# A change to a kernel

A Trainium2 kernel in raw Bass. Each change is traced through the code before it is run; then its result is given, and at the end why.

## The inputs

From the reference program:

~~~python
D_MODEL = 2048
BATCH = 1
SEQ = 256
DEPTH = 2
N_MEM = 256
EPS = 1e-6
N_EVEN = (DEPTH + 1) // 2
N_ODD = DEPTH // 2
SB_HEADS = 4
SB_HEAD_DIM = 256
SB_WIDTH = SB_HEADS * SB_HEAD_DIM
SB_BLOCK = 128
SB_MASK_VALUE = -1e4
POOL_WINDOWS = (2, 4, 8, 16)
POOL_GROUPS = len(POOL_WINDOWS)
POOL_WIDTH = D_MODEL - SB_WIDTH
POOL_GROUP_DIM = POOL_WIDTH // POOL_GROUPS
EVEN_IN = 3 * SB_WIDTH + POOL_WIDTH
GLA_HEADS = 4
GLA_KEY_DIM = D_MODEL // 2
GLA_VAL_DIM = D_MODEL
GLA_HK = GLA_KEY_DIM // GLA_HEADS
GLA_HV = GLA_VAL_DIM // GLA_HEADS
GLA_GATE_RANK = 16
GLA_GATE_NORMALIZER = 16.0
GLA_CHUNK = 64
ODD_IN = 2 * GLA_KEY_DIM + 2 * GLA_VAL_DIM + GLA_GATE_RANK
X_HEADS = 4
X_HEAD_DIM = D_MODEL // X_HEADS
D_FF = -(-8 * D_MODEL // (3 * 256)) * 256
kernel_name = "stickbreak_pool_gla_hybrid_trunk"
F32 = jnp.float32
_drawn_inputs = setup_inputs
def setup_inputs(seed: int = 0) -> dict:
    key = jax.random.key(seed)
    ks = jax.random.split(key, 20)
    def nrm(k, shape, fan_in):
        return jax.random.normal(k, shape, F32) * (fan_in ** -0.5)
    D = D_MODEL
    return {
        "x": jax.random.normal(ks[0], (BATCH, SEQ, D), F32),
        "mem": jax.random.normal(ks[1], (BATCH, N_MEM, D), F32),
        "norms": 1.0 + 0.1 * jax.random.normal(ks[2], (DEPTH, 6, D), F32),
        "mem_norm": 1.0 + 0.1 * jax.random.normal(ks[3], (D,), F32),
        "even_w_in": nrm(ks[4], (N_EVEN, D, EVEN_IN), D),
        "pool_w": nrm(ks[5], (N_EVEN, POOL_GROUPS, POOL_GROUP_DIM, POOL_GROUP_DIM), POOL_GROUP_DIM),
        "pool_scale": 1.0 + 0.1 * jax.random.normal(ks[6], (N_EVEN, POOL_WIDTH), F32),
        "even_w_out": nrm(ks[7], (N_EVEN, D, D), D),
        "odd_w_in": nrm(ks[8], (N_ODD, D, ODD_IN), D),
        "gla_gate_w": nrm(ks[9], (N_ODD, GLA_GATE_RANK, GLA_KEY_DIM), GLA_GATE_RANK),
        "gla_gate_b": 0.1 * jax.random.normal(ks[10], (N_ODD, GLA_KEY_DIM), F32),
        "gla_gnorm": 1.0 + 0.1 * jax.random.normal(ks[11], (N_ODD, GLA_HV), F32),
        "odd_w_out": nrm(ks[12], (N_ODD, GLA_VAL_DIM, D), GLA_VAL_DIM),
        "xattn_wq": nrm(ks[13], (DEPTH, D, D), D),
        "xattn_wk": nrm(ks[14], (DEPTH, D, D), D),
        "xattn_wv": nrm(ks[15], (DEPTH, D, D), D),
        "xattn_wo": nrm(ks[16], (DEPTH, D, D), D),
        "ffn_w_gate": nrm(ks[17], (DEPTH, D, D_FF), D),
        "ffn_w_up": nrm(ks[18], (DEPTH, D, D_FF), D),
        "ffn_w_down": nrm(ks[19], (DEPTH, D_FF, D), D_FF),
    }
def setup_inputs(seed=0):
    import zlib
    import numpy as np
    out = dict(_drawn_inputs(seed))
    spreads = {}
    factors = {}
    for name, (base, spread) in spreads.items():
        noise = np.random.default_rng([zlib.crc32(name.encode()), seed]).standard_normal(out[name].shape)
        drawn = base * np.exp(spread * noise) if base else spread * noise
        out[name] = __import__('jax').numpy.asarray(drawn.astype(out[name].dtype))
    for name, factor in factors.items():
        out[name] = (out[name] * factor).astype(out[name].dtype)
    return out
~~~

## The kernel

This version passes the check below. Parts that the changes do not touch are left out, as marked.

~~~python
from collections import namedtuple
from contextlib import ExitStack
import concourse.bass as bass
from concourse import mybir
F32 = mybir.dt.float32
F32R = mybir.dt.float32r
ALU = mybir.AluOpType
ACT = mybir.ActivationFunctionType
AX_X = mybir.AxisListType.X
P = 128
NB = 512
EPS = 1e-6
MASKED = -1e4
CHUNK = 2048
W_SLOTS = 4
HALF = CHUNK // 2
WIDE = 5
WORK = 4
SUMMED = 11
B11, B12, B22, B21 = 0, 1, 2, 3
Strip = namedtuple("Strip", "c n g a u")
def build(nc, x, mem, norms, mem_norm, even_w_in, pool_w, pool_scale, even_w_out, odd_w_in, gate_w,
          gate_b, gnorm, odd_w_out, wq, wk, wv, wo, w_gate, w_up, w_down, out):
    T, D = x.shape
    MT = T // P
    KT = D // P
    FF = w_gate.shape[2]
    FT = FF // P
    LAYERS = norms.shape[0]
# ... lines 30 to 34 left out
    XH, XD = 4, D // 4
    assert (T, D, MT, KT, LAYERS) == (256, 2048, 2, 16, 2) and FF % NB == 0
    plan = {}
# ... lines 38 to 43 left out
        before = 4 * g - sum(1 for k in loaded_sums if k < g)
# ... lines 45 to 137 left out
    def set_count(l, i, s):
        return SET_ROUNDS * l + 1 + SETS * i + SET_ORDER.index(s) + 1
    def added_by(name, i):
        return 2 * (ADDED.index(name) + i + 1)
    SPILLS = ["x_out0", "gu0", "gla_qk", "x_out1", "gu1"]
    RELOADS = ["x_out0", "gu0", "gla_qk", "mix_out1", "x_out1", "gu1"]
    def kept_count(name):
        return 32 * (SPILLS.index(name) + 1)
    def back_count(name):
        return 16 * (RELOADS.index(name) + 1)
    def turn_counts(name, i):
        pl, k = (plan["gla_qk_end"], 0) if name == "gla_qk" and i else (plan[name], i)
        return pl["r"] + k, pl["rf"] + k
    def roots_until(pre):
        return 2 if pre == "mem_norm" else 4 + 4 * (TURNS.index(pre) + 1)
    def strip_of(name, i=0):
        return plan[name]["strips"][i]
    def sums_used(name, i):
        return strip_of(name, i).c + 6 + W_SLOTS
    def cut(w, s):
        return w.rearrange("(s k p) n -> s p k n", s=4, p=P)[s]
    with ExitStack() as ctx:
        cursor = [(nc.sbuf_base + 31) // 32 * 32]
        def place(name, shape, dt, offset):
            return nc.alloc_sbuf_tensor_at(name, [P] + shape, dt, offset=offset)
# ... lines 163 to 169 left out
        def sem(name):
            return ctx.enter_context(nc.semaphore(name))
        KB = 1024
        wide = [sb(f"wide{k}", [CHUNK]) for k in range(WIDE)]
        w_hi = sb("w_hi", [W_SLOTS, CHUNK], F32R)
        w_sum = place("w_sum", [W_SLOTS, CHUNK], F32, cursor[0])
# ... lines 176 to 182 stand in the diff
        area = cursor[0]
        cursor[0] += 56 * KB
# ... lines 185 to 201 left out
        xg = place("xg", [MT, D], F32, area + 16 * KB)
# ... lines 203 to 211 stand in the diff
        sp_t = place("sp_t", [SBH, 384], F32, area + 38 * KB)
# ... lines 213 to 252 left out
        part = sb("part", [MT])
# ... lines 254 to 269 left out
        ps = ctx.enter_context(nc.psum_tensor("ps", [P, 8, NB], F32))
        kv_dram = nc.dram_tensor("kv_scratch", (LAYERS, 2, P, KT * T), F32, kind="Internal").ap()
        x_dram = nc.dram_tensor("x_scratch", (P, MT * D), F32, kind="Internal").ap()
# ... lines 273 to 282 left out
        x_kept = sem("x_kept")
        x_back = sem("x_back")
        hi_done = sem("hi_done")
        lo_done = sem("lo_done")
        w_used = sem("w_used")
        m0_done = sem("m0_done")
        bank_free = [sem(f"bank_free{i}") for i in range(8)]
        work_full = [None] * WORK + [sem(f"work_full{i}") for i in range(WORK, 8)]
# ... lines 291 to 294 left out
        pv_done = sem("pv_done")
# ... lines 296 to 302 stand in the diff
        pw_in = sem("pw_in")
# ... lines 304 to 315 left out
        x_done = sem("x_done")
# ... lines 317 to 360 left out
        hi_ev_at, n_ev = {}, 0
        for name, banks in ([("mem_norm", 8), ("pre_mix0", 8), ("sb_pv", 4), ("pool_map", 8), ("pre_x0", 8),
                             ("x_pv0", 8), ("pre_ff0", 8), ("pre_mix1", 8), ("gla_t", 8), ("pre_x1", 8),
                             ("x_pv1", 8), ("pre_ff1", 8)]):
# ... lines 365 to 419 left out
                    strips("gla_qk", odd_w_in)
                    strips("gla_v", odd_w_in, 2 * GH * GK)
                    strips("gla_r", odd_w_in, 2 * GH * GK + GH * GV)
                    strips("mix_out1", odd_w_out)
# ... lines 424 to 441 left out
        def _(pool):
# ... lines 443 to 467 left out
            def spill_x(xs):
                for m in range(MT):
                    pool.wait_ge(x_done, xs - 1 + m)
                    pool.dma_start(x_dram[:, m * D:(m + 1) * D], xres[:, m, :]).then_inc(x_kept, 16)
            def reload_x(kept, used):
                pool.wait_ge(x_kept, kept_count(kept))
                pool.wait_ge(w_used, used)
                pool.dma_start(xres[:].rearrange("p m n -> p (m n)"), x_dram).then_inc(x_back, 16)
# ... lines 476 to 487 left out
            load_gain(norms[0, 0])
# ... lines 489 to 496 stand in the diff
            for t in range((2 << 3) - 1):
# ... lines 498 to 522 left out
            for l in range(LAYERS):
                if l == 0:
                    load_pre_gain(norms[0, 2])
                    pool.wait_ge(w_used, sums_used("sb_vu", 1))
                    pool.dma_start(xres[:], x.rearrange("(m p) n -> p m n", p=P)).then_inc(x_again, 16)
                    pool.wait_ge(bank_free[7], plan["pool_map"]["r"] + 2)
                    load_gain(norms[0, 1])
                else:
# ... lines 531 to 535 left out
                    for t, q0 in ((0, 0), (1, P)):
                        part = gla_sc[:, :, t, q0:T]
# ... lines 538 to 543 left out
                    pool.wait_ge(gnorm_used, 1)
                    load_gain(norms[1, 1])
# ... lines 546 to 553 stand in the diff
                else:
                    pool.wait_ge(w_used, sums_used("mix_out0", 1))
# ... lines 556 to 565 stand in the diff
                reload_x(f"x_out{l}", sums_used(f"x_out{l}", 1))
                turn_roots()
                spill_x(2 * (3 * l + 2))
                for st in plan[f"gu{l}"]["strips"][1:]:
# ... lines 570 to 579 left out
                pool.wait_ge(w_used, strip_of(f"down{l}", 1).c + B_CHUNK + 6 + W_SLOTS)
# ... lines 581 to 596 left out
        def _(act):
# ... lines 598 to 608 left out
            def split_halves(st, s, halves=range(2)):
# ... lines 610 to 616 left out
                for h in halves:
                    if c == 0 and h:
                        landed(0)
                    part = slice(h * HALF, (h + 1) * HALF)
                    nc.scalar.activation(w_hi[:, c % W_SLOTS, part], src[:, part], ACT.Copy).then_inc(hi_done, 1)
            nothing = lambda: None
# ... lines 623 to 707 left out
            def round_transposes(name, m, chunks=(0,) * 4):
                pl = plan[name]
                for b in range(4):
                    if chunks[b]:
                        act.wait_ge(w_used, chunks[b] + W_SLOTS)
                    act.wait_ge(work_full[WORK + b], pl["rf"] + m + 1)
                    nc.scalar.activation(
                        act_hi[:, 4 * b:4 * b + 4, m * P:(m + 1) * P],
                        ps[:, WORK + b, :].rearrange("p (k t) -> p k t", t=P), ACT.Copy).then_inc(hi_ev, 1)
            def take_m0(st, q, dst, scale=None):
                def run():
                    act.wait_ge(m0_done, st.a + q + 1)
                    nc.scalar.activation(dst, ps[:, 2 * q, :], ACT.Copy, scale=by_token(scale, 0))\
                        .then_inc(bank_free[2 * q], 1)
                return run
            def take_both(st, q, reuse=(), scale=None):
                def run():
                    for m in range(MT):
                        if m == 0:
                            act.wait_ge(m0_done, st.a + q + 1)
                            for free in reuse:
                                act.wait_ge(*free)
                        else:
                            act.wait_ge(w_used, st.c + 4 * q + 4 + W_SLOTS)
                        nc.scalar.activation(nat[:, q, m, :], ps[:, 2 * q + m, :], ACT.Copy,
                                             scale=by_token(scale, m))\
# ... lines 734 to 740 stand in the diff
                        act.wait_ge(rstd_done, roots_until(pre))
                for i, st in enumerate(pl["strips"]):
# ... lines 743 to 748 stand in the diff
                                .then_inc(bank_free[b], 1)
                        return run
                    def reuse(q, i=i):
                        return ((work_full[WORK + 2 * q + 1], pl["rf"] + i),) if pl["rf"] + i else ()
# ... lines 753 to 811 left out
            def output(name, st_next, nxt):
                st, st1 = plan[name]["strips"]
                rest8(st)
                left_squares = lambda: (square_banks([(0, 0)], 0), square_banks([(1, 0)], 1))
                def take_right():
                    for m in range(MT):
                        if m == 0:
                            act.wait_ge(m0_done, st.a + 2)
                        else:
                            act.wait_ge(w_used, st.c + 8 + W_SLOTS)
                        cols, bank = slice(NB, 2 * NB), ps[:, 2 + m, :]
                        nc.scalar.activation(y[:, m, cols], bank, ACT.Copy)
                        nc.scalar.activation(hx[:, m, cols], bank, ACT.Square, accum_out=ssq_part[:, m, 1:2])                            .then_inc(bank_free[2 + m], 1)
                if st1.g is None:
                    lead(st1, left_squares, lambda: (square_banks([(2, 1)], 0), square_banks([(3, 1)], 1)))
                    rest8(st1, before_7=lambda: (square_banks([(0, 2)], 0), square_banks([(1, 2)], 1)))
                else:
                    lead(st1, left_squares, take_right, lambda: token_hi(name))
                    rest11(st1, y[:, 0, 3 * NB:], y[:, 1, 3 * NB:])
                return turn(st_next, last_quad(st1), nxt, st1.g is not None)
# ... lines 832 to 866 left out
            def x_square(m):
                def run():
                    act.wait_ge(x_in, 16)
                    square_x(m, y, hx)
                return run
            for l in range(LAYERS):
                if l:
                    act.wait_ge(kv_out[2 * l - 2], 16)
                mv = plan[f"mv{l}"]["strips"]
                if l == 0:
                    take_k = transposed("mk0", kx, mv[0], before_9=x_square(0),
                                        at_end=x_square(1), scale=rst_mem, pre="mem_norm")
                else:
                    take_k = transposed(f"mk{l}", kx, mv[0], scale=rst_mem, pre="mem_norm")
                def store_k():
                    pl = plan[f"mk{l}"]
                    for b in range(WORK, 8):
# ... lines 884 to 890 stand in the diff
                    round_transposes("pre_mix0", 0, (c + 7, c + 7, c + 10, c + 11))
                natural(mv[1], vx, 2 * NB, strip_of("mk1" if l == 0 else "sb_qk"), store_k, scale=rst_mem,
# ... lines 893 to 906 stand in the diff
                            nc.scalar.activation(zs[:, h, :], ps[:, WORK + h, 0:384], ACT.Copy, scale=SBD ** -0.5)\
# ... lines 908 to 922 left out
                    for b in (4, 6):
                        act.wait_ge(work_full[b], pl["rf"] + 1)
# ... lines 925 to 929 left out
                else:
                    def gate_rank():
                        act.wait_ge(gate_in, 16 * 4)
                        nc.scalar.activation(
                            gw_hi[:].rearrange("p k (r j) -> p k r j", j=RANK),
                            gw_raw[:].unsqueeze(2).broadcast_to([P, KT, 5, RANK]), ACT.Copy).then_inc(gw_done, 1)
# ... lines 936 to 943 left out
                    def gate_parts():
                        for t in range(8):
                            b, j = WORK + t // 2, t % 2
                            part = ps[:, b, j * T:(j + 1) * T]
# ... lines 948 to 959 left out
                    take_k = transposed("gla_qk", qk, v_strips[0], late, scale=rst, pre="pre_mix1", at_lead=gate_rank,
                                        before_8=root_row, before_9=rank_hi, at_end=gate_parts,
                                        behind_left=gate_logs)
# ... lines 963 to 1023 left out
                    split(nxt, 2)
                    silu_r(1, 1)
# ... lines 1026 to 1042 stand in the diff
                        nc.scalar.activation(px[:, h, m, :], ps[:, WORK + h, m * T:(m + 1) * T], ACT.Exp,
                                             bias=xmax[:, h, m:m + 1], scale=xs_scale[:, m:m + 1],
# ... lines 1045 to 1052 stand in the diff
                late = output(f"x_out{l}", strip_of(f"gu{l}"), f"pre_ff{l}")
                pl = plan[f"gu{l}"]
                gu = pl["strips"]
                def silu(i):
                    for m in range(MT):
                        if m == 0:
                            act.wait_ge(m0_done, gu[i].a + 1)
                        elif i == 0:
                            act.wait_ge(w_used, gu[i].c + 4 + W_SLOTS)
                        else:
                            act.wait_ge(w_used, gu[i].c + 9 + W_SLOTS)
                        if i < 2:
                            act.wait_ge(bank_free[2 + m], gu[i].u + 1)
# ... lines 1066 to 1069 left out
                def take_mid(i):
                    for b in range(WORK, 8):
                        act.wait_ge(work_full[b], pl["rf"] + i + 1)
                    nc.scalar.activation(mid[:, 4 * i:4 * i + 4, :], ps[:, WORK:8, 0:T], ACT.Copy)\
                        .then_inc(mid_taken, 1)
                rest8(gu[0], late, lambda: (act.wait_ge(rstd_done, roots_until(f"pre_ff{l}")), silu(0)))
                lead(gu[1], before_2=lambda: token_hi(f"gu{l}"))
                for i in range(1, STRIPS):
                    taken = l * 2 * (STRIPS - 1) + 2 * (i - 1)
                    rest11(gu[i], q_sb[:], p5_sb[:], ((prod_done, taken),) if taken else (),
                           before_9=lambda: take_mid(i - 1))
# ... lines 1081 to 1165 left out
        def _(dve):
# ... lines 1167 to 1303 left out
            def rest_transposes(name, m, banks=range(4)):
                e0 = hi_ev_at[name]
                for b in banks:
                    dve.wait_ge(hi_ev, e0 + 4 * m + b + 1)
# ... lines 1308 to 1311 left out
            def take_m1(st, q, dst, scale=None):
                def run():
                    dve.wait_ge(w_used, st.c + 4 * q + 4 + W_SLOTS)
                    src = ps[:, 2 * q + 1, :]
                    ins = nc.vector.tensor_copy(dst, src) if scale is None else \
# ... lines 1317 to 1329 stand in the diff
                                .then_inc(bank_free[b], 1)
                        return run
                    nx = pl["strips"][i + 1] if i == 0 else nxt
                    if st.g is None:
                        first_sums, other_sums = token_adds(name)
                        rest8(st, nothing, other_sums, lambda: (before_6(), first_sums()) if name == "gla_qk" else
                              (first_sums(), before_6()))
# ... lines 1337 to 1342 stand in the diff
                    before_5 = take_last if i else lambda: (take_last(), second())
                return before_5
            def natural(st, dst, col, nxt, before_5=nothing, before_7=nothing, before_1=nothing, at_end=nothing,
# ... lines 1346 to 1367 left out
            def x_update(m):
                nc.vector.scalar_tensor_tensor(out=xres[:, m, :], in0=y[:, m, :], scalar=rstd[:, m:m + 1],
                                               in1=xres[:, m, :], op0=ALU.mult, op1=ALU.add).then_inc(x_done, 1)
# ... lines 1371 to 1390 left out
            def turn(st, last, nxt, known=False, summed=False, x_ready=(), fresh=False, first_row_zero=False):
# ... lines 1392 to 1414 left out
                def late():
# ... lines 1416 to 1471 left out
            def output(name, st_next, nxt, x_ready, x_again_ready=(), first_row_zero=False):
                strips = plan[name]["strips"]
                first, second = strips
                def scale(i, q):
                    def run():
                        for m in range(MT):
                            if m == 0:
                                dve.wait_ge(m0_done, strips[i].a + q + 1)
                            else:
                                dve.wait_ge(w_used, strips[i].c + 4 * q + 4 + W_SLOTS)
                            scaled_h(2 * q + m, m, 2 * i + q)
                            scaled_y(2 * q + m, m, 2 * i + q).then_inc(y_scaled, 1)
# ... lines 1484 to 1517 left out
                lead(second, scale(0, 0), nothing, lambda: token_lo(name))
                rest11(second, before_7=scale_right, before_9=lambda: snaps_to_banks(second, y[:, 0, 3 * NB:], y[:, 1, 3 * NB:]))
                for m in range(MT):
# ... lines 1521 to 1528 stand in the diff
                        sl = slice(first_tile + 2 * k, first_tile + 2 * k + 2)
                        nc.vector.tensor_tensor(act_lo[:, sl, :], ps[:, b, :].rearrange("p (k t) -> p k t", t=T),
                                                act_hi[:, sl, :].bitcast(F32), ALU.subtract)\
                            .then_inc(bank_free[b], 1)
                    else:
                        for j in range(2):
                            t = 2 * k + j
                            dve.wait_ge(hi_ev, e0 + 2 * k + 2)
                            ins = nc.vector.scalar_tensor_tensor(
                                out=act_lo[:, first_tile + t, :], in0=ps[:, b, j * T:(j + 1) * T],
                                scalar=scale[:, t:t + 1], in1=act_hi[:, first_tile + t, :].bitcast(F32),
                                op0=ALU.mult, op1=ALU.subtract)
                        ins.then_inc(bank_free[b], 1)
            first = strip_of("mk0")
            dve.wait_ge(work_full[4], plan["vec"]["rf"] + 1)
# ... lines 1544 to 1546 left out
            def rest_mem(b, halves):
                e0 = hi_ev_at["mem_norm"]
                for j in range(2):
                    bank = WORK + 2 * (b % 2) + j
                    dve.wait_ge(hi_ev, e0 + 2 * b + j + 1)
# ... lines 1552 to 1564 left out
            def x_normed(m):
                def run():
                    if m == 0:
                        gain_ready()
                        root_ready()
                    normed(m, y, gain)
                return run
            for l in range(LAYERS):
                if l:
                    dve.wait_ge(kv_out[2 * l - 2], 16)
                mv = plan[f"mv{l}"]["strips"]
                take_k = transposed(f"mk{l}", kx, mv[0], scale=rst_mem)
# ... lines 1577 to 1583 stand in the diff
                        before_3=(lambda: rest_transposes("pre_mix0", 0)) if l else nothing)
            for l in range(LAYERS):
                if l == 0:
# ... lines 1587 to 1589 left out
                    def band_less_one():
                        dve.wait_ge(consts_done, 8)
                        for k in range(MT):
                            part = band[:, :, k, k * P:(k + 1) * P]
                            nc.vector.tensor_tensor(part, part, ident[:].unsqueeze(1).broadcast_to([P, 4, P]),
                                                    ALU.subtract).then_inc(band_done, 1)
# ... lines 1596 to 1600 left out
                    def log_weights():
                        for h in range(SBH):
                            dve.wait_ge(work_full[WORK + h], plan["sb_sum"]["rf"] + 1)
# ... lines 1604 to 1616 left out
                else:
# ... lines 1618 to 1642 left out
                    take_k = transposed("gla_qk", qk, v_strips[0], late, scale=rst, at_lead=gate_rank,
                                        before_7=rank_scaled, before_9=rank_lo)
# ... lines 1645 to 1728 left out
                    def last_gate(m):
                        times_gate(m, 1, slice(3 * NB, 4 * NB)).then_inc(o_done, 1)
# ... lines 1731 to 1744 left out
                late = output(f"mix_out{l}", strip_of(f"xq{l}"), f"pre_x{l}",
                              ((x_again, 16) if l == 0 else (x_back, back_count("gla_qk")),),
                              ((x_back, back_count("mix_out1")) if l else (x_again, 32),), l == 0)
                def score_scales():
# ... lines 1749 to 1755 stand in the diff
                                                 AX_X, ALU.max))
                    nc.vector.tensor_tensor(xmax[:, h, :], xden[:, h, :], xs_less, ALU.mult)\
                        .then_inc(max_done, MT)
                def shares(h):
                    dve.wait_ge(exp_done, (l * XH + h) * MT + 2)
                    then(nc.vector.reciprocal(xrec[:, h, :], xden[:, h, :]))
                    for m in range(MT):
# ... lines 1763 to 1783 stand in the diff
                gu = pl["strips"]
                def times_up(m):
                    dve.wait_ge(bank_free[m], gu[0].u + 2)
                    if m == 0:
                        dve.wait_ge(m0_done, gu[0].a + 2)
                    else:
                        dve.wait_ge(w_used, gu[0].c + 8 + W_SLOTS)
# ... lines 1791 to 1793 left out
                def gather(i, taken=False):
                    if not taken:
                        right_banks(gu[i], (q_sb[:], p5_sb[:]))
                    dve.wait_ge(work_full[7], pl["rf"] + i)
                    for m, up in enumerate((q_sb, p5_sb)):
                        dve.wait_ge(bank_free[m], gu[i].u + 2)
                        dve.wait_ge(bank_free[2 + m], gu[i].u + 2)
# ... lines 1801 to 1926 left out
        def _(pe):
# ... lines 1928 to 1930 left out
            def mm(dst, lhs, rhs, start=True, stop=True, loose=False):
                return nc.tensor.matmul(dst, lhs, rhs, start=start, stop=stop, skip_group_check=loose)
# ... lines 1933 to 2077 left out
                def run(m):
                    if left_sem is None:
                        pe.wait_ge(ready_sem, n0 + m + 1)
                    for b in range(4):
                        if left_sem is not None and b % 2 == 0:
                            pe.wait_ge(*((ready_sem, n0 + m + 1) if b else (left_sem, m + 1)))
                        emptied(WORK + b, pl, m)
                        for k in range(4):
                            ins = nc.tensor.transpose(ps[:, WORK + b, k * P:(k + 1) * P],
                                                      src[:, m, (4 * b + k) * P:(4 * b + k + 1) * P], ident[:])
                        ins.then_inc(work_full[WORK + b], 1)
# ... lines 2089 to 2096 left out
            def transposed(name, source=None, sums_at=None, after_first=None, inside=(None,) * 3):
                pl = plan[name]
                for i, st in enumerate(pl["strips"]):
                    def turned(q, i=i):
                        return lambda: transpose_quad(name, i, q)
                    if st.g is None:
                        if source == "mem_norm":
                            opening_mem(st)
                        else:
                            opening(name, source, turned_by[source])
                        quad(st, 1, turned(0))
                    else:
                        strip11(st, sums_at, after_first, inside[0], turned(0), inside[1], inside[2])
                    after_first = turned(1)
                return after_first
            def output(name, nxt, opened=False, ready=None):
                first, second = plan[name]["strips"]
                if not opened:
                    quad(first, 0, ready=ready)
                quad(first, 1)
                if second.g is None:
                    quad(second, 0)
                    quad_by_tile(second, 1, at_end=next_norm(nxt))
                else:
                    strip11(second, name, at_end=next_norm(nxt))
# ... lines 2122 to 2177 left out
            for l in range(LAYERS):
# ... lines 2179 to 2235 left out
                else:
                    def rank():
# ... lines 2238 to 2244 left out
                        dst = ps[0:80, 4, 0:T]
# ... lines 2246 to 2309 left out
                            pe.wait_ge(bank_free[b], plan["pool_map"]["r"] + 2)
# ... lines 2311 to 2324 stand in the diff
                    pe.wait_ge(p_done, (l * XH + h) * MT + 2)
                    emptied(b, plan[f"x_pt{l}"])
# ... lines 2327 to 2329 left out
                                                      px[:, h, m, k * P:(k + 1) * P], ident[:])
# ... lines 2331 to 2352 stand in the diff
                for h in range(1, XH):
                    weighted(h)
                def weighed(s):
                    for g in (2 * s, 2 * s + 1):
                        pe.wait_ge(bank_free[g % 4], plan[f"x_pv{l}"]["u"] + g // 4 + 2)
                output(f"x_out{l}", f"pre_ff{l}", ready=weighed)
                pu = plan[f"gu{l}"]
                gu = pu["strips"]
                def transpose_mid(i):
                    for m in range(MT):
                        if i == 0:
                            pe.wait_ge(bank_free[2 + m], gu[0].u + 2)
# ... lines 2365 to 2446 left out
~~~

## The check

Each version is built for the chip and then run in the instruction-level simulator with its race detector on. The run must end, and the outputs must be finite and agree with the reference within bounds. A version can fail by a data race, a semaphore race, a deadlock, NaN or inf, wrong values, a read of memory that it has not written, or a refusal by the build. The simulator fills memory that was never written with NaN and refuses most reads of bytes that still belong to an earlier tile. The race detector takes semaphore waits and drains, with what follows from them, as order. Queue order serves between TensorE's matmuls and transposes, except in the row-tile case below; on another engine it does not order a compute instruction's write after an earlier compute instruction's read, whatever the distance. It also counts as data races, when nothing orders them, two engines on one PSUM bank and 32-partition quadrant, reads included; two matmuls from different row tiles of one tiling mode into one bank and quadrant; and two Pool instructions in which different Q7 cores both read or both write the same 16 partitions, the cores being counted from each operand's start partition. A wait on an engine's compute instruction covers its earlier compute instructions. Most reads of SBUF or PSUM bytes last written under another tensor's name are refused, padding included.

## Change 1, to the kernel above

~~~diff
--- before.py
+++ after.py
@@ -176,7 +176,9 @@
         w_lo = sb("w_lo", [W_SLOTS, CHUNK], F32R)
         xres_at = cursor[0]
         xres = sb("xres", [MT, D])
+        act_hi_at = cursor[0]
         act_hi = sb("act_hi", [KT, T], F32R)
+        act_lo_at = cursor[0]
         act_lo = sb("act_lo", [KT, T], F32R)
         stage_at = cursor[0]
         nat = sb("nat", [2, MT, NB])
@@ -203,9 +205,16 @@
         hx = place("hx", [MT, D], F32, area + 32 * KB)
         kx = place("kx", [KT, T], F32, area + 16 * KB)
         vx = place("vx", [MT, D], F32, area + 32 * KB)
-        qx = place("qx", [KT, T], F32, area)
+        q_hi = place("q_hi", [KT, T], F32R, area)
+        q_lo = place("q_lo", [KT, T], F32R, xres_at)
+        k_lo = place("k_lo", [KT, T], F32R, area + 16 * KB)
+        k_hi = place("k_hi", [KT, T], F32R, area + 32 * KB)
+        v_raw = place("v_raw", [2 * XH, MT, T], F32, act_lo_at)
+        v_hi = place("v_hi", [2 * XH, MT, T], F32R, act_hi_at)
+        v_lo = place("v_lo", [2 * XH, MT, T], F32R, act_lo_at)
         px = place("px", [XH, MT, T], F32, area + 48 * KB)
-        pxt = place("pxt", [XH, MT, T], F32, area + 16 * KB)
+        pxt_hi = place("pxt_hi", [XH, MT, T], F32R, area + 16 * KB)
+        pxt_lo = place("pxt_lo", [XH, MT, T], F32R, area + 32 * KB)
         qk = place("qk", [KT, T], F32, area)
         vu = place("vu", [MT, D], F32, area + 16 * KB)
         zs = place("zs", [SBH, 384], F32, area + 32 * KB)
@@ -296,7 +305,14 @@
         gain_in = sem("gain_in")
         pre_gain_in = sem("pre_gain_in")
         kv_out = [sem(f"kv_out{i}") for i in range(2 * LAYERS)]
-        kv_in = sem("kv_in")
+        k_in = sem("k_in")
+        v_in = [sem(f"v_in{h}") for h in range(4)]
+        q_rounded = sem("q_rounded")
+        k_rounded = sem("k_rounded")
+        k_split = sem("k_split")
+        v_rounded = sem("v_rounded")
+        v_split = sem("v_split")
+        pt_rounded = sem("pt_rounded")
         small_in = sem("small_in")
         gate_in = sem("gate_in")
         gnorm_in = sem("gnorm_in")
@@ -489,8 +505,8 @@
             roots([0, 1])
             pool.wait_ge(h_done, 2)
             pool.wait_ge(work_full[7], plan[f"mk{LAYERS - 1}"]["rf"] + 2)
-            for s_kv in kv_out:
-                pool.wait_ge(s_kv, 16)
+            for k, s_kv in enumerate(kv_out):
+                pool.wait_ge(s_kv, 16 * (1 + k % 2))
             for g in range(4):
                 nc.gpsimd.memset(band[:, g, :, :], 1.0 / (2 << g)).then_inc(pool_step, 1)
             pool.wait_ge(pool_step, 3 + 4)
@@ -546,8 +562,8 @@
                     load_pre_gain(norms[1, 2])
                     reload_x("gla_qk", sums_used("gla_r", 1))
                     pool.wait_ge(o_done, MT)
-                for s_kv in kv_out:
-                    pool.wait_ge(s_kv, 16)
+                for k, s_kv in enumerate(kv_out):
+                    pool.wait_ge(s_kv, 16 * (1 + k % 2))
                 if l:
                     sum_f4("mix_out1", 1, odd_w_out)
                     reload_x("gla_qk", sums_used("mix_out1", 1))
@@ -556,10 +572,12 @@
                     pool.dma_start(xres[:], x.rearrange("(m p) n -> p m n", p=P)).then_inc(x_again, 16)
                 turn_roots()
                 pool.wait_ge(h_done, 2 * NORMS.index(f"pre_x{l}") + 2)
-                pool.dma_start(kx[:].rearrange("p k t -> p (k t)"), kv_dram[l, 0]).then_inc(kv_in, 16)
+                pool.dma_start(kx[:].rearrange("p k t -> p (k t)"), kv_dram[l, 0]).then_inc(k_in, 16)
                 spill_x(2 * (3 * l + 1))
-                pool.wait_ge(w_used, sums_used(f"xq{l}", 1))
-                pool.dma_start(vx[:].rearrange("p m n -> p (m n)"), kv_dram[l, 1]).then_inc(kv_in, 16)
+                pool.wait_ge(w_used, strip_of(f"xq{l}", 1).c + SUMMED + W_SLOTS)
+                for h in range(XH):
+                    pool.dma_start(v_raw[:, 2 * h:2 * h + 2, :, :].rearrange("p g m n -> p (g m n)"),
+                                   kv_dram[l, 1][:, 1024 * h:1024 * (h + 1)]).then_inc(v_in[h], 16)
                 pool.wait_ge(pv_done, 8 * (l + 1))
                 load_pre_gain(norms[l, 4])
                 load_gain(norms[l, 3])
@@ -734,7 +752,7 @@
                             .then_inc(bank_free[2 * q + m], 1)
                 return run
             def transposed(name, dst, nxt, before_5=nothing, second=nothing, scale=None, pre=None, at_lead=nothing,
-                           before_8=nothing, before_9=nothing, at_end=nothing, behind_left=nothing):
+                           before_8=nothing, before_9=nothing, at_end=nothing, behind_left=nothing, split_t=False):
                 pl = plan[name]
                 def first_use():
                     if scale is not None:
@@ -743,6 +761,13 @@
                     def take_t(q, i=i):
                         def run():
                             b = WORK + 2 * q
+                            if split_t:
+                                for b, k in ((b, 8 * i + 4 * q), (b + 1, 8 * i + 4 * q + 2)):
+                                    act.wait_ge(work_full[b], turn_counts(name, i)[1] + 1)
+                                    nc.scalar.activation(dst[:, k:k + 2, :],
+                                                         ps[:, b, :].rearrange("p (k t) -> p k t", t=T), ACT.Copy)\
+                                        .then_inc(q_rounded, 1)
+                                return
                             act.wait_ge(work_full[b], turn_counts(name, i)[1] + 1)
                             nc.scalar.activation(dst[:, 8 * i + 4 * q:8 * i + 4 * q + 2, :],
                                                  ps[:, b, :].rearrange("p (k t) -> p k t", t=T), ACT.Copy)\
@@ -884,7 +909,7 @@
                         act.wait_ge(bank_free[b], pl["r"] + 3)
                     act.dma_start(kv_dram[l, 0], kx[:].rearrange("p k t -> p (k t)")).then_inc(kv_out[2 * l], 16)
                 if l:
-                    act.wait_ge(kv_out[2 * l - 1], 16)
+                    act.wait_ge(kv_out[2 * l - 1], 16 * MT)
                 natural(mv[0], vx, 0, mv[1], take_k, scale=rst_mem)
                 def round_x():
                     c = mv[1].c
@@ -893,14 +918,16 @@
                         before_3=round_x if l else nothing)
                 for b in range(4):
                     act.wait_ge(bank_free[b], mv[1].u + 2)
-                act.dma_start(kv_dram[l, 1], vx[:].rearrange("p m n -> p (m n)")).then_inc(kv_out[2 * l + 1], 16)
+                for m in range(MT):
+                    act.dma_start(kv_dram[l, 1].rearrange("p (g m n) -> p m g n", m=MT, n=T)[:, m, :, :],
+                                  vx[:, m, :].rearrange("p (g n) -> p g n", n=T)).then_inc(kv_out[2 * l + 1], 16)
             for l in range(LAYERS):
                 if l == 0:
                     round_transposes("pre_mix0", 1)
                     vu_strips = plan["sb_vu"]["strips"]
                     take_k = transposed("sb_qk", qk, vu_strips[0])
-                    for s_kv in kv_out:
-                        act.wait_ge(s_kv, 16)
+                    for k, s_kv in enumerate(kv_out):
+                        act.wait_ge(s_kv, 16 * (1 + k % 2))
                     def scores():
                         for h in range(SBH):
                             act.wait_ge(work_full[WORK + h], plan["sb_z"]["rf"] + 1)
@@ -1026,17 +1053,32 @@
                     split(nxt, 3)
                     round_transposes("gla_t", 1)
                 late = output(f"mix_out{l}", strip_of(f"xq{l}"), f"pre_x{l}")
-                take_q = transposed(f"xq{l}", qx, strip_of(f"x_out{l}"), late)
+                def round_k(i):
+                    def run():
+                        act.wait_ge(k_in, 16 * (l + 1))
+                        act.wait_ge(w_used, sums_used(f"xq{l}", 1))
+                        nc.scalar.activation(k_hi[:, 8 * i:8 * i + 8, :], kx[:, 8 * i:8 * i + 8, :], ACT.Copy)\
+                            .then_inc(k_rounded, 1)
+                    return run
+                take_q = transposed(f"xq{l}", q_hi, strip_of(f"x_out{l}"), late, before_9=round_k(0),
+                                    at_end=round_k(1), split_t=True)
                 act.wait_ge(xs_ready, 2 * (l + 1))
                 def take_pt(h):
                     act.wait_ge(work_full[WORK + h], plan[f"x_pt{l}"]["rf"] + 1)
-                    nc.scalar.activation(pxt[:, h, :, :], ps[:, WORK + h, :].rearrange("p (k t) -> p k t", t=T), ACT.Copy)\
-                        .then_inc(bank_free[WORK + h], 1)
+                    nc.scalar.activation(pxt_hi[:, h, :, :], ps[:, WORK + h, :].rearrange("p (k t) -> p k t", t=T),
+                                         ACT.Copy).then_inc(pt_rounded, 1)
+                def round_v(h):
+                    act.wait_ge(v_in[h], 16 * (l + 1))
+                    nc.scalar.activation(v_hi[:, 2 * h:2 * h + 2, :, :], v_raw[:, 2 * h:2 * h + 2, :, :], ACT.Copy)\
+                        .then_inc(v_rounded, 1)
                 for h in range(XH):
                     if h == 0:
                         take_q()
+                    if h == 2:
+                        round_v(0)
                     if h == 3:
                         take_pt(0)
+                        take_pt(1)
                     for m in range(MT):
                         k = (l * XH + h) * MT + m
                         act.wait_ge(max_done, k + 1)
@@ -1045,8 +1087,13 @@
                                              accum_out=xden[:, h, m:m + 1]).then_inc(exp_done, 1)
                     act.wait_ge(exp_done, (l * XH + h) * MT + 2)
                     act.sem_inc(bank_free[WORK + h], 1)
+                round_v(1)
                 take_pt(2)
+                take_pt(3)
+                round_v(2)
                 for g in range(8):
+                    if g == 2:
+                        round_v(3)
                     act.wait_ge(pv_done, 8 * l + g + 1)
                     nc.scalar.activation(act_hi[:, 2 * g:2 * g + 2, :], ps[:, g % 4, :].rearrange("p (k t) -> p k t", t=T),
                                          ACT.Copy).then_inc(hi_ev, 1)
@@ -1317,13 +1364,23 @@
                         nc.vector.tensor_scalar(dst, src, scale[:, 1:2], None, ALU.mult)
                     ins.then_inc(bank_free[2 * q + 1], 1)
                 return run
+            q_taken = [0]
             def transposed(name, dst, nxt, before_6=nothing, second=nothing, scale=None, at_lead=nothing,
-                           before_7=nothing, before_9=nothing):
+                           before_7=nothing, before_9=nothing, at_end=nothing, q_hi=None):
                 pl, before_5 = plan[name], before_6
                 for i, st in enumerate(pl["strips"]):
                     def take_t(q, i=i):
                         def run():
                             b = WORK + 2 * q + 1
+                            if q_hi is not None:
+                                for b, k in ((b - 1, 8 * i + 4 * q), (b, 8 * i + 4 * q + 2)):
+                                    q_taken[0] += 1
+                                    dve.wait_ge(q_rounded, q_taken[0])
+                                    nc.vector.tensor_tensor(dst[:, k:k + 2, :],
+                                                            ps[:, b, :].rearrange("p (k t) -> p k t", t=T),
+                                                            q_hi[:, k:k + 2, :].bitcast(F32), ALU.subtract)\
+                                        .then_inc(bank_free[b], 1)
+                                return
                             dve.wait_ge(work_full[b], turn_counts(name, i)[1] + 1)
                             nc.vector.tensor_copy(dst[:, 8 * i + 4 * q + 2:8 * i + 4 * q + 4, :],
                                                   ps[:, b, :].rearrange("p (k t) -> p k t", t=T))\
@@ -1337,6 +1394,7 @@
                         lead(nx, take_t(0), at_lead, lambda: token_lo(name))
                     else:
                         rest11(st, before_5, before_7, before_9)
+                        at_end()
                         lead(nx, nothing, lambda: (right_banks(st, (nat[:, 1, 0, :], nat[:, 1, 1, :]), scale),
                                                    take_t(0)()))
                     take_last = take_t(1)
@@ -1521,8 +1579,8 @@
                     dve.wait_ge(bank_free[m], second.u + 1)
                 return turn(st_next, last_quad(second), nxt, True, True, x_again_ready,
                             first_row_zero=first_row_zero)
-            def rest_tiles(name, banks, first_tile, scale=None):
-                e0 = hi_ev_at[name]
+            def rest_tiles(name, banks, first_tile, scale=None, skipped=0):
+                e0 = hi_ev_at[name] + skipped
                 for k, b in enumerate(banks):
                     if scale is None:
                         dve.wait_ge(hi_ev, e0 + k + 1)
@@ -1577,7 +1635,7 @@
                 if l == 0:
                     take_last, take_k = take_k, lambda: (take_last(), x_roots())
                 if l:
-                    dve.wait_ge(kv_out[2 * l - 1], 16)
+                    dve.wait_ge(kv_out[2 * l - 1], 16 * MT)
                 natural(mv[0], vx, 0, mv[1], take_k, nothing if l else x_normed(0), scale=rst_mem)
                 natural(mv[1], vx, 2 * NB, strip_of("mk1" if l == 0 else "sb_qk"), nothing,
                         nothing if l else x_normed(1), scale=rst_mem,
@@ -1749,7 +1807,16 @@
                     root_ready()
                     nc.vector.tensor_scalar(xs_scale, rst, XD ** -0.5, None, ALU.mult).then_inc(xs_ready, 1)
                     nc.vector.tensor_scalar(xs_less, rst, -XD ** -0.5, None, ALU.mult).then_inc(xs_ready, 1)
-                take_q = transposed(f"xq{l}", qx, strip_of(f"x_out{l}"), late, second=score_scales)
+                def rest_k(i):
+                    def run():
+                        dve.wait_ge(k_rounded, 2 * l + i + 1)
+                        nc.vector.tensor_tensor(k_lo[:, 8 * i:8 * i + 8, :], kx[:, 8 * i:8 * i + 8, :],
+                                                k_hi[:, 8 * i:8 * i + 8, :].bitcast(F32), ALU.subtract)\
+                            .then_inc(k_split, 1)
+                    return run
+                take_q = transposed(f"xq{l}", q_lo, strip_of(f"x_out{l}"), late, second=score_scales,
+                                    before_9=rest_k(0), at_end=rest_k(1), q_hi=q_hi,
+                                    at_lead=lambda: dve.wait_ge(x_kept, kept_count(f"x_out{l}")))
                 def largest(h):
                     dve.wait_ge(work_full[WORK + h], plan[f"x_s{l}"]["rf"] + 1)
                     then(nc.vector.tensor_reduce(xden[:, h, :], ps[:, WORK + h, :].rearrange("p (m t) -> p m t", t=T),
@@ -1763,21 +1830,35 @@
                         nc.vector.tensor_scalar(px[:, h, m, :], px[:, h, m, :], xrec[:, h, m:m + 1], None, ALU.mult)\
                             .then_inc(p_done, 1)
                 def take_pt(h):
-                    dve.wait_ge(work_full[WORK + h], plan[f"x_pt{l}"]["rf"] + 1)
-                    nc.vector.tensor_copy(pxt[:, h, :, :], ps[:, WORK + h, :].rearrange("p (k t) -> p k t", t=T))\
+                    dve.wait_ge(pt_rounded, XH * l + h + 1)
+                    nc.vector.tensor_tensor(pxt_lo[:, h, :, :],
+                                            ps[:, WORK + h, :].rearrange("p (k t) -> p k t", t=T),
+                                            pxt_hi[:, h, :, :].bitcast(F32), ALU.subtract)\
                         .then_inc(bank_free[WORK + h], 1)
+                def rest_v(h):
+                    dve.wait_ge(v_rounded, XH * l + h + 1)
+                    part = slice(2 * h, 2 * h + 2)
+                    nc.vector.tensor_tensor(v_lo[:, part, :, :], v_raw[:, part, :, :],
+                                            v_hi[:, part, :, :].bitcast(F32), ALU.subtract).then_inc(v_split, 1)
                 largest(0)
                 take_q()
                 shares(0)
                 largest(1)
                 shares(1)
+                rest_v(0)
                 largest(2)
+                take_pt(0)
+                shares(2)
                 take_pt(1)
-                shares(2)
                 largest(3)
                 shares(3)
+                rest_v(1)
+                take_pt(2)
                 take_pt(3)
-                rest_tiles(f"x_pv{l}", [k % 4 for k in range(8)], 0)
+                rest_v(2)
+                rest_tiles(f"x_pv{l}", [0, 1], 0)
+                rest_v(3)
+                rest_tiles(f"x_pv{l}", [2, 3, 0, 1, 2, 3], 4, skipped=2)
                 late = output(f"x_out{l}", strip_of(f"gu{l}"), f"pre_ff{l}", (),
                               ((x_back, back_count(f"x_out{l}")),))
                 pl = plan[f"gu{l}"]
@@ -2311,14 +2392,16 @@
                 output(f"mix_out{l}", f"pre_x{l}", l == 1, mixed)
                 turn_q = transposed(f"xq{l}", f"pre_x{l}", f"xq{l}")
                 pl = plan[f"x_s{l}"]
-                pe.wait_ge(kv_in, 32 * (l + 1))
+                pe.wait_ge(k_split, 2 * (l + 1))
                 def scored(h):
                     b = WORK + h
                     emptied(b, plan[f"x_s{l}"])
                     for m in range(MT):
-                        for d in range(4):
-                            ins = mm(ps[:, b, m * T:(m + 1) * T], qx[:, 4 * h + d, m * P:(m + 1) * P],
-                                     kx[:, 4 * h + d, :], d == 0, d == 3)
+                        for q_part, k_part in ((q_hi, k_hi), (q_lo, k_hi), (q_hi, k_lo)):
+                            for d in range(4):
+                                ins = mm(ps[:, b, m * T:(m + 1) * T], q_part[:, 4 * h + d, m * P:(m + 1) * P],
+                                         k_part[:, 4 * h + d, :], q_part is q_hi and k_part is k_hi and d == 0,
+                                         k_part is k_lo and d == 3)
                     ins.then_inc(work_full[b], 1)
                 def turn_shares(h):
                     b = WORK + h
@@ -2331,22 +2414,24 @@
                     ins.then_inc(work_full[b], 1)
                 def weighted(h):
                     pe.wait_ge(bank_free[WORK + h], plan[f"x_pt{l}"]["r"] + 2)
+                    pe.wait_ge(v_split, XH * l + h + 1)
                     for g in (2 * h, 2 * h + 1):
                         b = g % 4
                         pe.wait_ge(bank_free[b], plan[f"x_pv{l}"]["u"] + g // 4 + 1)
                         for d in range(2):
-                            t = 2 * g + d
-                            for k in range(2):
-                                ins = mm(ps[:, b, d * T:(d + 1) * T], vx[:, k, t * P:(t + 1) * P],
-                                         pxt[:, h, k, :], k == 0, k == 1)
+                            for v_part, p_part in ((v_hi, pxt_hi), (v_lo, pxt_hi), (v_hi, pxt_lo)):
+                                for k in range(MT):
+                                    ins = mm(ps[:, b, d * T:(d + 1) * T], v_part[:, g, k, d * P:(d + 1) * P],
+                                             p_part[:, h, k, :], v_part is v_hi and p_part is pxt_hi and k == 0,
+                                             p_part is pxt_lo and k == 1)
                         ins.then_inc(pv_done, 1)
                 scored(0)
                 turn_q()
                 scored(1)
                 scored(2)
                 turn_shares(0)
+                scored(3)
                 turn_shares(1)
-                scored(3)
                 turn_shares(2)
                 weighted(0)
                 turn_shares(3)
~~~

### Trace

1. The diff, hunk by hunk.
- Placement: `act_hi_at`, `act_lo_at` are recorded. `qx` becomes `q_hi` (area) and `q_lo` (xres bytes). `k_lo` lies on `kx` (area+16K) and `k_hi` at area+32K. `v_raw`/`v_lo` lie on `act_lo`, `v_hi` on `act_hi`. `pxt_hi` is at area+16K and `pxt_lo` at area+32K.
- Semaphores: `k_in`, `v_in[4]`, `q_rounded`, `k_rounded`, `k_split`, `v_rounded`, `v_split`, `pt_rounded`.
- Pool: odd `kv_out` waits become 32; K loads on `k_in`; V loads as four DMAs after `c + SUMMED + W_SLOTS`.
- ScalarE: `split_t` in `transposed`; V stored as two DMAs in (g m n) order; `round_k`, `round_v`, `take_pt` for all heads.
- VectorE: residuals of q, k, v, pt; `rest_tiles` with `skipped`; a wait on `x_kept` as `at_lead`.
- TensorE: three products per score and per weighted value; `scored(3)` moves before `turn_shares(1)`.

2. V through DRAM. A row of `kv_dram[l, 1]` has 4096 elements = 8·2·256. The store for m puts `vx[:, m, g*256+n]` at (g, m, n). The load for h takes elements 1024h to 1024h+1023 into `v_raw[:, 2h:2h+2]`, which is g = 2h, 2h+1. `weighted` reads `v_part[:, g, k, d*P:(d+1)*P]`, the old column (2g+d)·128. The values agree. Two stores of 16 make 32: the list waits give `16 * (1 + k % 2)` = 32 for odd k, and the reuse waits give `16 * MT` = 32. Closed.

3. Can the V load overwrite `act_lo` too early? `take_both` waits `st.c + 4 * q + 4 + W_SLOTS` for the chunks of quad q, so a count of c+n+W_SLOTS means n chunks used. With n = 11 all products of the second xq strip are finished, and TensorE reads no `act_lo` of that norm afterwards. These products depend on no later Pool instruction, so the stricter wait makes no cycle. Closed by `strip_of(f"xq{l}", 1).c + SUMMED + W_SLOTS`.

4. K. `round_k(i)` waits `k_in` 16(l+1) and `sums_used`, c+6+W_SLOTS, the same count that guarded the old `vx` load at area+32K. `round_k(0)` stands before chunk 9 and `round_k(1)` at the end, when chunks 0 to 5 have been supplied, so no cycle arises. `rest_k(i)` waits `k_rounded` 2l+i+1 and writes `k_lo` element for element over its own input `kx`; ScalarE has read that half already. TensorE waits `k_split` 2(l+1). Closed.

5. Q counts. ScalarE takes (i, q) = (0,0), (0,1), (1,0), (1,1), two banks each, 8 increments per layer. At (0,0) it handles banks 4, 5 with tiles 0, 2; at (1,1) banks 6, 7 with tiles 12, 14. VectorE sets b = WORK+2q+1 and handles b-1, b with the same tiles, waiting 1 to 8, then 9 to 16 for l = 1. Each bank still gets one `bank_free` increment, after both reads. The two engines are ordered on each bank by `q_rounded`. Closed.

6. Is `q_lo` ready for the scores? `scored(0)` waits bank 4, last freed at (1,0), which covers tiles 0 to 11. `scored(1)` waits bank 5. Heads 2 and 3 wait banks 6 and 7, freed at (1,1). The bytes are written under the names `q_hi` and `q_lo`. Closed.

7. Does `q_lo` overwrite xres while the spill still reads it? `spill_x` makes two DMAs of 16 onto `x_kept`; `kept_count("x_out0")` = 32 and `kept_count("x_out1")` = 128, the fourth spill. The counts are right. The wait sits in `at_lead`, while the first `q_lo` writes are in `take_t(0)`: `lead(nx, take_t(0), at_lead, ...)`. The argument order does not settle the run order, and the body of VectorE's `lead` is left out. If the first hook ran before the second, tiles 0 to 3 would be unordered with the first spill DMA. ScalarE's `lead(st1, left_squares, take_right, ...)` leans towards that order, yet it is another definition. No printed line decides. The suspicion stays open.

8. Reload of xres. `reload_x(x_out)` waits `sums_used(x_out, 1)`, reached by TensorE matmuls behind all scores, so the `q_lo` reads are over. Closed.

9. `pxt` over K. `pxt_hi[h]` and `pxt_lo[h]` take bytes 2h to 2h+2 KiB; K head h takes 4h to 4h+4 KiB. All four pt heads cover only K heads 0 and 1. ScalarE writes head 0 after `work_full[4]` of `turn_shares(0)`, issued after `scored(2)`. The Trainium skill's TensorE page says matmuls start and complete in program order. VectorE follows through `pt_rounded`. Closed.

10. Is the new interleaving a cycle?
- TensorE: s0, turn_q, s1, s2, t0, s3, t1, t2, w0, t3.
- ScalarE: exp0, exp1, round_v0, exp2, pt0, pt1, exp3, v1, pt2, pt3, v2.
- VectorE: max0, q, shares0, max1, shares1, v0, max2, pt0, shares2, pt1, max3, shares3, v1, pt2, pt3, v2.
- VectorE pt0 needs exp2, whose maximum precedes it. ScalarE pt1 needs t1, behind s3; s3 needs only bank 7 from `take_q`. exp3 needs max3, after VectorE pt1, which needs ScalarE pt1, already issued. t2 needs shares2, and t3 follows w0, which needs `v_split` 1 and pt0. No cycle.

11. Tail. w2 reuses banks 0 and 1, freed by `rest_tiles(..., [0, 1], 0)`, which needs ScalarE g = 0, 1, from w0. It also needs `v_split` 3, from `rest_v(2)` before it. `round_v(3)` follows g = 1 and `rest_v(3)` follows those two banks; w3 needs `v_split` 4. The second call has first_tile 4, `skipped=2`, hence hi_ev e0+3 to e0+8 and tiles 4 to 15. No cycle, and no count is missed.

12. `v_hi` and `v_lo` under the new activations. `v_hi[:, g]` and `act_hi[:, 2g:2g+2]` are both bytes 2g to 2g+2 KiB. ScalarE writes group g after `pv_done` 8l+g+1, when TensorE has read group g. VectorE writes `act_lo` after the matching `hi_ev`. `round_v(0)` comes after ScalarE's `take_q`, whose transposes follow every xq matmul. VectorE's reads of `v_hi` precede `v_split`, hence `pv_done`. Closed.

13. Operands and sums. `q_hi·k_hi + q_lo·k_hi + q_hi·k_lo` starts once and stops once for each m, 12 matmuls. The start for m = 1 clears the bank's written-bits but not data, as the Trainium skill's PSUM page states, and group m = 0 is finished. V uses 6 matmuls the same way. Both operands are F32R, output 256 columns. Each VectorE subtraction has at most one PSUM input. The placements reuse existing bytes, so space does not grow.

14. The counts, layouts, aliases and queue order all close. The riskiest new access is the first `q_lo` write over xres. The `x_kept` wait in `at_lead` covers it only if that hook runs before `take_t(0)`, and the deciding body is left out. The deliberate wait carries the exact count, and no printed line shows a fault. The forecast is a pass, with a data race as the main alternative.

Verdict before the run: it passes the check (chance of passing: 64 in 100).

### Result

The version failed with a data race.

~~~text
RaceCondition: Single-core race (core 0)
WRITE(q_lo_82) without proper synchronization with prior op READ(xres_57) that updates None to 16, but this WRITE only waited on None >= 0. The prior op is SDMA packets on SWDGE queue 0 (qPoolDynamic) engines 0,1,2,3,4,5,6,7,8,9,10,11,12,13,14,15 (#10 on engine 0).
Prior Instruction I-1269 :  PL DMACopy wait:S[x_done]>=1 out=[dt.float32@x_scratch_set:[[4096, 128], [1, 2048]]] in=[dt.float32@xres_57_set:[[4096, 128], [1, 2048]]] queue=qPoolDynamic mode=Copy oob_is_err=True cce_op=AluOpType.bypass single_packet=False ant_dge_precooked=False  update:S[x_kept]+=16
Current Instruction I-5988 : DVE TensorTensor wait:S[q_rounded]>=1 out=[dt.float32r@q_lo_82_set:[[4096, 128], [1, 512]]] in=[dt.float32@ps_set+2048:[[4096, 128], [1, 512]], dt.float32@q_hi_81_set:[[4096, 128], [1, 512]]] op=AluOpType.subtract  update:S[bank_free4]++1
~~~

## Trying a fix

Step 7 found this. `q_lo_82` is written from bank 4, in `take_t(0)`, behind only `q_rounded` 1. The `x_done` 1 DMA is the first half of `spill_x(2)`. Its `x_kept` wait in `at_lead` came too late and belongs inside `take_t`.

~~~diff
--- before.py
+++ after.py
@@ -1374,4 +1374,6 @@
                             b = WORK + 2 * q + 1
                             if q_hi is not None:
+                                if q_taken[0] % 8 == 0:
+                                    dve.wait_ge(x_kept, kept_count(f"x_out{q_taken[0] // 8}"))
                                 for b, k in ((b - 1, 8 * i + 4 * q), (b, 8 * i + 4 * q + 2)):
                                     q_taken[0] += 1
@@ -1816,6 +1818,5 @@
                     return run
                 take_q = transposed(f"xq{l}", q_lo, strip_of(f"x_out{l}"), late, second=score_scales,
-                                    before_9=rest_k(0), at_end=rest_k(1), q_hi=q_hi,
-                                    at_lead=lambda: dve.wait_ge(x_kept, kept_count(f"x_out{l}")))
+                                    before_9=rest_k(0), at_end=rest_k(1), q_hi=q_hi)
                 def largest(h):
                     dve.wait_ge(work_full[WORK + h], plan[f"x_s{l}"]["rf"] + 1)
~~~

The wait now directly precedes the first `q_lo` write of each layer: `q_taken` is 0 or 8 there, giving `x_kept` 32 or 128. Both spill DMAs are then complete before VectorE overwrites `xres`. The spill needs only the earlier norm and updates, which likely stand before the first `q_lo` write, so a cycle is improbable. The main risk is a second race among the new aliases that the first message hid. Chance of passing: 81 in 100.

The patched version read memory that it had not written, or went out of bounds.

~~~text
RuntimeError: Attempt to read data for sbuf tensor xres_57 (id: 14) accessed memory that's potentially conflicting with
  - q_lo_82 (line 162, 
~~~

### A second try, on top of the first

The first fault is gone; one that it hid now shows. A read of `xres_57` meets bytes last written as `q_lo_82`; the message is cut before the instruction. After `spill_x(2 * (3 * l + 1))`, `q_lo` replaces the residual, and the only reload waits `sums_used("x_out", 1)`, 6 chunks into that strip. VectorE's `output` for `x_out` is given `x_ready` as `()`, whereas `mix_out1` waits the `gla_qk` reload first and the `mix_out1` reload later. The reader is thus likely the early use in `output`. The change placed `q_lo` there without this early reload. The repair has to restore `xres` after the scores. Pool's `pv_done` 8(l+1) proves every `q_lo` read over, so a reload fits there, with its own place in `RELOADS`.

~~~diff
--- before.py
+++ after.py
@@ -141,5 +141,5 @@
         return 2 * (ADDED.index(name) + i + 1)
     SPILLS = ["x_out0", "gu0", "gla_qk", "x_out1", "gu1"]
-    RELOADS = ["x_out0", "gu0", "gla_qk", "mix_out1", "x_out1", "gu1"]
+    RELOADS = ["xq0", "x_out0", "gu0", "gla_qk", "mix_out1", "xq1", "x_out1", "gu1"]
     def kept_count(name):
         return 32 * (SPILLS.index(name) + 1)
@@ -580,4 +580,5 @@
                                    kv_dram[l, 1][:, 1024 * h:1024 * (h + 1)]).then_inc(v_in[h], 16)
                 pool.wait_ge(pv_done, 8 * (l + 1))
+                reload_x(f"x_out{l}", strip_of(f"xq{l}", 1).c + SUMMED + W_SLOTS)
                 load_pre_gain(norms[l, 4])
                 load_gain(norms[l, 3])
@@ -1861,5 +1862,5 @@
                 rest_v(3)
                 rest_tiles(f"x_pv{l}", [2, 3, 0, 1, 2, 3], 4, skipped=2)
-                late = output(f"x_out{l}", strip_of(f"gu{l}"), f"pre_ff{l}", (),
+                late = output(f"x_out{l}", strip_of(f"gu{l}"), f"pre_ff{l}", ((x_back, back_count(f"xq{l}")),),
                               ((x_back, back_count(f"x_out{l}")),))
                 pl = plan[f"gu{l}"]
~~~

The reload gives `xres` back its bytes before `output` uses them: `x_back` reaches 16 for `xq0`, 32 for `x_out0`, 96 for `xq1` and 112 for `x_out1`. Everything that `pv_done` 8(l+1) needs stands before `output` on VectorE, so no cycle appears. The risks are that the cut message meant an earlier reader, or that a left-out line counts reloads otherwise. No space is added. Chance of passing: 77 in 100.

The patched version passed the check.

The pass shows that it is enough for `xres` to hold x again before `output` for `x_out`, and that the `RELOADS` counts agree. It does not name the reader, which the try guessed from left-out lines; the patched version was not run on a chip. The patch cures both faults and keeps the whole change. It costs one more DMA of `x_dram` per layer. Moving `q_lo` off `xres_at` would also serve, but no printed line shows free room.

## Why change 1 failed

Two rules decide the case. By the check's rule, only semaphore waits or drains, with what follows from them, order a VectorE write after a DMA's read; the position of the wait therefore mattered, and its count was right. Before the change `qx` lay at `area`, so nothing overwrote `xres` during the spill.

The second rule is that most reads of bytes last written under another tensor's name are refused. That `qx` placement had also kept x in `xres` from the norm to `output(f"x_out{l}", ...)`, which is likely why an empty `x_ready` was sound; the lines of `output` that use `x_ready` are left out. Once `q_lo` lay there, x had to be loaded back after the last score product and before that use.

On a chip both faults could do harm. The Trainium skill's DMA page makes the full completion count the sign that a transfer has finished, and nothing awaited it before the write; a late DMA would store q residuals as x in `x_dram`. Without the early reload, a use of `xres` would take q residuals for x, with no error raised.

The trace in hindsight. Step 7 found the pair and then left it open: "The argument order does not settle the run order". The printed calls gave more. ScalarE names one hook in `lead(gu[1], before_2=lambda: token_hi(...))`, and the same `token_hi` is the third hook in `lead(st1, left_squares, take_right, lambda: token_hi(name))`. VectorE's calls put `token_lo` in the same place. So the first hook very likely runs before the second, and step 14 should have ranked the race first. Its sentence that the aliases all close is false, since the alias of `q_lo` on `xres` held both faults.

Step 8 is incomplete. It closed the reload after the scores but never asked who reads `xres` between them. `output(f"x_out{l}", ..., (), ...)` gives no `x_ready`, whereas both `mix_out` layers give one wait for `x_ready` and a later one for `x_again_ready`. The run after the first try showed this second fault. The patched version passed with a reload after `pv_done` and a wait for it as `x_ready`. The first try could have looked for this reader, since its forecast named only a second race.

Step 6 overstates one range. The release of bank 4 at (1,0) comes after tiles 8 and 9 and before bank 5's tiles 10 and 11, so it covers tiles 0 to 9. Its conclusion stands, since `scored(0)` reads tiles 0 to 3 of q.

To carry over. When a new tensor is placed over a live buffer, see that the very first new write is ordered after every remaining read of the old contents, checking hook order, and list every later reader of those contents to see that they are restored before it reads.
